# A change to a kernel

A Trainium2 kernel in raw Bass. Each change is traced through the code before it is run; then its result is given, and at the end why.

## The inputs

From the reference program:

~~~python
D_MODEL = 1024
BATCH = 1
SEQ = 256
DEPTH = 2
DEC_BATCH = 8
DEC_SEQ = 8
PAST_LEN = 2048
PAGE_SIZE = 128
GLA_HEADS = 4
GLA_DK = D_MODEL // 16
GLA_DV = D_MODEL // 8
GLA_LOWRANK = 16
GLA_TAU = 16.0
RET_HEADS = 4
RET_DK = D_MODEL // 16
RET_DV = D_MODEL // 8
ROPE_BASE = 10000.0
MIX_CHUNK = 32
XA_HEADS = 4
XA_DH = D_MODEL // 8
MEM_LEN = 256
D_FF = ((8 * D_MODEL // 3 + 255) // 256) * 256
CONV_W = 3
NORM_EPS = 1e-6
N_BRANCH = 3
SPLIT_SIZES = (GLA_HEADS * GLA_DK, GLA_HEADS * GLA_DK, GLA_HEADS * GLA_DV, GLA_HEADS * GLA_DV, GLA_LOWRANK,
               RET_HEADS * RET_DK, RET_HEADS * RET_DK, RET_HEADS * RET_DV, RET_HEADS * RET_DV,
               XA_HEADS * XA_DH, N_BRANCH * D_MODEL)
IN_COLS = sum(SPLIT_SIZES)
kernel_name = 'gla_retnet_memxattn_convffn_step'
~~~

The reference program's inputs, by name, type and shape:

~~~text
x_prompt: float32 [1, 256, 1024]
x_sample: float32 [8, 8, 1024]
mem_prompt: float32 [1, 256, 1024]
state_gla: float32 [2, 8, 4, 64, 128]
state_ret: float32 [2, 8, 4, 64, 128]
state_ffn_conv: float32 [2, 8, 2, 2816]
cache_mem_k: float32 [2, 8, 256, 4, 128]
cache_mem_v: float32 [2, 8, 256, 4, 128]
norm1_g: float32 [2, 1024]
w_in: float32 [2, 1024, 6672]
gla_a_up: float32 [2, 16, 256]
gla_a_b: float32 [2, 256]
gla_onorm_g: float32 [2, 512]
ret_gnorm_g: float32 [2, 512]
mem_norm_g: float32 [2, 1024]
w_mem_kv: float32 [2, 1024, 1024]
w_br_gla: float32 [2, 512, 1024]
w_br_ret: float32 [2, 512, 1024]
w_br_xa: float32 [2, 512, 1024]
b_gate: float32 [2, 3072]
w_out: float32 [2, 1024, 1024]
norm2_g: float32 [2, 1024]
w_up: float32 [2, 1024, 5632]
conv_w: float32 [2, 3, 2816]
conv_b: float32 [2, 2816]
w_down: float32 [2, 2816, 1024]
final_g: float32 [1024]
~~~

## The kernel

This version passes the check below. Parts that the changes do not touch are left out, as marked.

~~~python
import math
from contextlib import ExitStack
import concourse.bass as bass
import numpy as np
from concourse import mybir
D_MODEL, SEQ, DEPTH, DEC_BATCH, DEC_SEQ, PAST = 1024, 256, 2, 8, 8, 2048
HEADS, DK, DV, LOWRANK, CHUNK, MEM = 4, 64, 128, 16, 32, 256
D_FF, CONV_W, ROPE_BASE = 2816, 3, 10000.0
P = 128
KT_ = D_MODEL // P
NS = DEC_BATCH * DEC_SEQ
T = SEQ + NS
# ... lines 13 to 16 left out
UW = 8 * P
XSCALE = float(DV) ** -0.5
U_PAR, U_MK, U_MV, U_GA, U_XQ, U_QK, U_GV, U_RV, U_SIL, U_GATE = 0, 1, 5, 9, 10, 14, 22, 26, 30, 38
U_BR, U_OUT, U_UP1, U_DN1, U_UP2, U_DN2, UNITS = 62, 74, 82, 106, 118, 138, 148
C_N1, C_N2, C_MN, C_BG, C_CW, C_CB, C_AB, C_ON, C_GN, C_AU = 0, 8, 16, 24, 48, 114, 136, 138, 142, 146
C_CS = C_AU + 256
NPAR = C_CS + FT * 16
K_ID, K_ONE, K_CEN, K_PERM, K_MASK, K_COS, K_SIN = 0, 128, 256, 384, 512, 832, 1152
K_DQ, K_DK, K_RST, K_DE, K_BM, K_CM, NCON = 1472, 2112, 2752, 3072, 3076, 3084, 3088
def build_trunk(nc, w, x_in, mem_in, cache_k, cache_v, st_in, consts, final_g,
# ... lines 27 to 31 left out
    with ctx:
        def sb(name, shape, dt=f32):
            return ctx.enter_context(nc.sbuf_tensor(name, shape, dt))
        def sem(name):
            return ctx.enter_context(nc.semaphore(name))
        raw = sb("raw", [P, 4, UW])
        whi = sb("whi", [P, 4, UW], f32r)
        wlo = sb("wlo", [P, 2, UW], f32r)
        x = sb("x", [P, KT_, T])
        hh = sb("hh", [P, KT_, T], f32r)
        hl = sb("hl", [P, KT_, T], f32r)
        oh = sb("oh", [P, 12, T], f32r)
        ol = sb("ol", [P, 12, T], f32r)
        par = sb("par", [P, NPAR])
# ... lines 46 to 48 left out
        rmem_t = sb("rmem_t", [P, 16])
# ... lines 50 to 61 left out
        def at(o, *dims):
            n = math.prod(dims)
            v = arena[:, o:o + n]
            if len(dims) == 2:
                v = v.rearrange("p (a b) -> p a b", a=dims[0])
            if len(dims) == 3:
                v = v.rearrange("p (a b c) -> p a b c", a=dims[0], b=dims[1])
            return v
        o_qk = ar(8 * T)
# ... lines 71 to 73 left out
        memraw = at(o_v, KT_, MEM)
# ... lines 75 to 85 left out
        s0 = at(o_s + 1024, 2, 8, P)
# ... lines 87 to 92 left out
        pT = at(o_g + 8448, 2, 2, MEM)
        sS = at(o_g + 9472, 512)
        zsb, tmpa, ln1 = at(o_sil, 2, T), at(o_sil + 2 * T, 2, T), at(o_sil + 4 * T, 2, T)
        bcum, eb = at(o_sil + 6 * T, 2, T), at(o_gn, 2, T)
        enb, ee = at(o_sil + 2 * T, 2, T), at(o_sil + 4 * T, 2, T)
        rt = at(o_gn + 2 * T, 2, T)
        osb, gsq, gri, of_ = at(o_gn, 2 * T), at(o_gn + 2 * T, 2 * T), at(o_ke, 2 * T), at(o_ke + 2 * T, 2 * T)
        PART = (slice(0, 2 * SEQ), slice(2 * SEQ, 2 * T))
# ... lines 101 to 106 stand in the diff
        AP_ = 258 + 80
        apad = [at(o_g + i * 340, 340) for i in range(2)]
        cc = [[at(o_g + 700 + (3 * i + k) * 340, 340) for k in range(3)] for i in range(2)]
        gg = [at(o_g + 2800 + i * 340, 340) for i in range(2)]
        ff, tb = at(o_g + 3500, 2, T), at(o_g + 3500 + 2 * T, 2, T)
        ident, ones, cent, perm = (con[:, k:k + P] for k in (K_ID, K_ONE, K_CEN, K_PERM))
        pb = [ctx.enter_context(nc.psum_tensor(f"bank{i}", [P, 512], f32)) for i in range(8)]
        A, C, B = pb[0:2], pb[2:4], pb[4:8]
        RB = [A[0], A[1], B[3]]
        loaded = [sem(f"unit_loaded{i}") for i in range(4)]
        hi_ready, lo_ready, unit_done = sem("hi_ready"), sem("lo_ready"), sem("unit_done")
        x_in_s, con_s, mem_s, fg_s = sem("x_loaded"), sem("consts_loaded"), sem("mem_loaded"), sem("final_g_loaded")
        cache_s = [sem(f"cache_loaded{i}") for i in range(4)]
        st_s = [sem(f"state_loaded{i}") for i in range(2)]
# ... lines 121 to 127 stand in the diff
        xscore, xmax, xexp, xp_ready = sem("xscores_done"), sem("xmax_ready"), sem("xexp_ready"), sem("xprobs_ready")
        xpt, xpt_ready, xo_done, xoh, xol = sem("xprobs_turned"), sem("xprobsT_ready"), sem("xout_done"), sem("xout_hi"), sem("xout_lo")
        xk_used, xv_used, xst = sem("cache_k_used"), sem("cache_v_used"), sem("sample_scoresT_ready")
        z_done, ln_ready, b_ready, eb_ready = sem("z_done"), sem("ln_ready"), sem("cumsum_ready"), sem("decays_ready")
        rot_done, rot_used, ke_ready, qd_ready = sem("rot_done"), sem("rot_used"), sem("kend_ready"), sem("qdkd_ready")
        v_ready, kt_done, kt_ready, ktm_ready, ktc_ready = (sem(n) for n in ("v_ready", "kendT_done", "kendT_ready", "kendT_of_batches", "kendT_of_chunks"))
        up_done, sc_done, scm_ready, s_ready = sem("chunk_updates_done"), sem("scores_done"), sem("scores_masked"), sem("states_ready")
        o_done, us_done, snew = sem("o_done"), sem("sample_updates_done"), sem("sample_states_new")
        osb_ready, xc_done, gsq_ready, gss_done, gsr_ready = sem("o_copied"), sem("o_centred"), sem("o_squared"), sem("o_square_summed"), sem("o_rms_ready")
        of_ready, ohr, olr = sem("o_final"), sem("o_hi_ready"), sem("o_lo_ready")
        sig_ready, sil_ready = sem("sigmoid_ready"), sem("silu_ready")
        br_used, mg_ready, mgh, mgl = sem("branch_products_used"), sem("merged_ready"), sem("merged_hi"), sem("merged_lo")
        x_ready = sem("x_updated")
        ap_ready = sem("a_scaled")
# ... lines 142 to 147 stand in the diff
        ACT_PER, DVE_PER = PER["act"], PER["dve"]
        act_n, dve_n = [0], [0]
        block = ctx.enter_context(nc.Block())
        @block.sync
        def _(sp):
            sp.dma_start(con[:, 0:K_MASK], consts[:, 0:K_MASK]).then_inc(mat_s, 16)
            for j in range(2):
                sp.dma_start(memraw[:, 4 * j:4 * j + 4, :], mem_in[:, 4 * j:4 * j + 4, :]).then_inc(mem0_s[j], 16)
# ... lines 156 to 163 left out
            with sp.Fori(1, DEPTH * UNITS // 4) as i:
                for s in range(4):
                    src = w[sp.snap(i * 4 + s)]
                    sp.wait_ge(hi_ready, i * 4 + s - 3)
                    sp.wait_ge(lo_ready, i * 4 + s - 3)
                    sp.dma_start(raw[:, s, :], src).then_inc(loaded[s], 16)
        @block.gpsimd
        def _(pool):
            def lo(u, s, l, iv=0):
                pool.wait_ge(hi_ready, l * UNITS + iv + u + 1)
                pool.wait_ge(unit_done, l * UNITS + iv + u - 1)
                pool.tensor_tensor(out=wlo[:, s % 2, :], in0=raw[:, s, :], in1=whi[:, s, :].bitcast(f32),
                                   op=ALU.subtract).then_inc(lo_ready, 1)
# ... lines 177 to 182 stand in the diff
                lo(2, 2, l)
                lo(3, 3, l)
# ... lines 185 to 190 stand in the diff
            def link(ins):
                act_n[0] += 1
                ins.then_inc(act_c, 1)
                return ins
            def wait_chain():
                act.wait_ge(act_c, l[0] * ACT_PER + act_n[0])
            def hi(u, iv=0):
                s = u % 4
                act.wait_ge(loaded[s], (l[0] * UNITS + iv + (u - s)) * 4 + 16)
                if not (isinstance(iv, int) and iv + u < 4):
                    act.wait_ge(unit_done, l[0] * UNITS + iv + u - 3)
                nc.scalar.activation(whi[:, s, :], raw[:, s, :], ACT.Copy).then_inc(hi_ready, 1)
            def done(u, iv=0):
                act.wait_ge(unit_done, l[0] * UNITS + iv + u + 1)
            def squares(j, base):
                act.wait_ge(sq_used, l[0] * 16 + base + j - 1)
                nc.scalar.activation(sq[:, j % 2, :], x[:, j, :], ACT.Square).then_inc(sq_ready, 1)
# ... lines 208 to 211 left out
            for j in range(KT_):
# ... lines 213 to 215 left out
                nc.scalar.activation(sq[:, j % 2, 0:MEM], memraw[:, j, :], ACT.Square).then_inc(sq_ready, 1)
            act.wait_ge(sq_used, 8)
            nc.scalar.activation(rs[:, 0:MEM], B[0][:, 0:MEM], ACT.Sqrt, bias=zp[:, 0:1], scale=1.0 / D_MODEL).then_inc(rs_ready, 1)
            act.wait_ge(x_in_s, 32)
            for j in range(4):
                act.wait_ge(sq_used, 8 + j - 1)
# ... lines 222 to 229 stand in the diff
                nc.scalar.activation(par[:, :], raw[:, 0, 0:NPAR], ACT.Copy).then_inc(hi_ready, 1)
# ... lines 231 to 240 stand in the diff
                hi(3)
                for m in (6, 7):
                    act.wait_ge(x_ready, lv * 24 + 16 + m + 1)
                    squares(m, 8)
                hi(4)
                done(U_MK)
                hi(U_MK + 4)
                rms(C[1], lv * 16 + 16)
# ... lines 249 to 252 left out
                act.dma_start(mk_out[lv], memK).then_inc(out_s["mk"], 16)
                act.wait_ge(rmt_ready, 1)
                for u in range(U_MV, U_GA):
                    done(u)
                    if u == U_GA - 1:
                        for mtile in range(2):
                            nc.scalar.activation(memV[:, mtile, :], B[mtile][:, :], ACT.Copy, scale=rmem_t[:, 8 * mtile:8 * mtile + 1]).then_inc(memv_ready, 1)
                    hi(u + 4)
                    for j in (2 * (u - U_MV), 2 * (u - U_MV) + 1):
                        act.wait_ge(hf_ready, lv * 8 + j + 1)
                        nc.scalar.activation(oh[:, j, :], hf[:, j, :], ACT.Copy).then_inc(hh_ready, 1)
                act.wait_ge(memv_ready, lv * 2 + 2)
                act.dma_start(mv_out[lv], memV).then_inc(out_s["mv"], 16)
                done(U_GA)
                nc.scalar.activation(tmpa[0:LOWRANK, 0, :], A[U_GA % 2][0:LOWRANK, 0:T], ACT.Copy).then_inc(evac, 1)
                hi(U_GA + 4)
                for h in range(4):
                    u = U_XQ + h
                    done(u)
                    nc.scalar.activation(xq[:, h, :], A[u % 2][:, 0:T], ACT.Copy).then_inc(evac, 1)
# ... lines 273 to 361 left out
                for u in (U_GV + 2, U_GV + 3):
                    done(u)
                    if u == U_RV - 1:
                        for a in range(3):
                            nc.scalar.activation(vt[:, 0, a, :], B[a][:, :], ACT.Copy).then_inc(v_ready, 1)
# ... lines 367 to 369 left out
                for u in range(U_RV, U_SIL):
                    done(u)
                    if u == U_SIL - 1:
                        for a in range(3):
                            nc.scalar.activation(vt[:, 1, a, :], RB[a][:, :], ACT.Copy).then_inc(v_ready, 1)
                    hi(u + 4)
                    for p in ((0, 1, 2), (3,), (), ())[u - U_RV]:
                        act.wait_ge(kt_done, lv * 4 + p + 1)
                        nc.scalar.activation(kT[:, p].rearrange("p a b -> p (a b)"), B[p % 3][:, 0:3 * P], ACT.Copy).then_inc(kt_ready, 1)
# ... lines 379 to 382 left out
                act.wait_ge(out_s["mk"], lv * 16 + 16)
                act.wait_ge(out_s["mv"], lv * 16 + 16)
                act.wait_ge(xol, lv * 5 + 5)
                for p in range(2):
                    act.dma_start(s0[:, p], st_in[lv, p]).then_inc(st_s[p], 16)
                def gated(u):
                    done(u)
                    if u < U_GATE:
                        i = u - U_SIL
                        nc.scalar.activation(sil[:, i, :], A[u % 2][:, 0:T], ACT.Sigmoid).then_inc(sig_ready, 1)
                    else:
                        j = u - U_GATE
                        nc.scalar.activation(G[:, j, :], A[u % 2][:, 0:T], ACT.Sigmoid,
                                             bias=par[:, C_BG + j:C_BG + j + 1]).then_inc(evac, 1)
                    hi(u + 4)
                for p in range(4):
                    u = U_SIL + 8 * p
                    gated(u)
                    gated(u + 1)
# ... lines 402 to 431 stand in the diff
                        act.dma_start(s0[:, p], st_in[lv, p + 2]).then_inc(st_s[p], 16)
                for mp in range(4):
                    for b in range(3):
                        hi_u = U_BR + 3 * mp + b
                        done(hi_u)
                        hi(hi_u + 4)
                    for mm in range(2):
                        m = 2 * mp + mm
                        act.wait_ge(mg_ready, lv * 8 + m + 1)
                        nc.scalar.activation(oh[:, m, :], mf[:, m, :], ACT.Copy).then_inc(mgh, 1)
                for m in range(KT_):
# ... lines 443 to 446 left out
                    nc.scalar.activation(hh[:, m, :], x[:, m, :], ACT.Copy, scale=par[:, C_N2 + m:C_N2 + m + 1]).then_inc(hh_ready, 1)
                    squares(m, 16)
                rms(B[3], lv * 16 + 24)
                def ups(u0, n, j0):
                    with act.Fori(0, n // 2) as i:
                        for s in range(2):
# ... lines 453 to 456 left out
                            nc.scalar.activation(sv[:, :, 0:2], par[:, bass.ds(k * 16 + C_CS, 16)].rearrange("p (b t) -> p b t", b=8),
                                                 ACT.Copy).then_inc(a_ready, 1)
# ... lines 459 to 466 left out
                            hi(u + 5, i * 4)
                            act.wait_ge(f_ready, lv * FT + i * 2 + (j0 + s + 1) + 8)
                            nc.scalar.activation(oh[:, i * 2 + s, :], ff[:, s, :], ACT.Copy).then_inc(fh_ready, 1)
                ups(U_UP1, FA, 0)
                for u in range(U_DN1, U_UP2):
                    done(u)
                    hi(u + 4)
                ups(U_UP2, FB, FA)
# ... lines 475 to 485 stand in the diff
                act.wait_ge(out_s["conv"], lv * 16 + 16)
                act.wait_ge(mem_s, lv * 16 + 16)
                act.wait_ge(out_s["sst0"], lv * 32 + 32)
                act.wait_ge(out_s["sst1"], lv * 32 + 32)
                assert act_n[0] == ACT_PER
            l[0] = DEPTH
            for m in range(4, KT_):
# ... lines 493 to 501 stand in the diff
            V = nc.vector
            def link(ins):
                dve_n[0] += 1
                ins.then_inc(dve_c, 1)
                dve.wait_ge(dve_c, l[0] * DVE_PER + dve_n[0])
            V.memset(zp[:, 0:1], EPS).then_inc(prol, 1)
            V.memset(zp[:, 1:2], GEPS).then_inc(prol, 1)
# ... lines 509 to 514 stand in the diff
            dve.wait_ge(x_in_s, 32)
            dve.sem_inc(x_ready, 24)
            for e in range(2):
                V.memset(qz[64 - 64 * e:128 - 64 * e, e, :], 0.0).then_inc(qz_zero, 1)
            dve.sem_inc(f_ready, 8)
            def inverse_rms(rv):
                dve.wait_ge(rs_ready, rv)
                link(V.reciprocal(rs[:, :], rs[:, :]))
            def norm(gain, hv, xh, xl):
                for j in range(KT_ + 1):
                    if j < KT_:
                        V.scalar_tensor_tensor(out=hf[:, j, :], in0=x[:, j, :], scalar=gain[:, j:j + 1], in1=rs[:, :],
                                               op0=ALU.mult, op1=ALU.mult).then_inc(hf_ready, 1)
                    if j and xh is not None:
                        dve.wait_ge(hh_ready, hv + j)
                        V.tensor_tensor(out=xl[:, j - 1, :], in0=hf[:, j - 1, :], in1=xh[:, j - 1, :].bitcast(f32),
                                        op=ALU.subtract).then_inc(hl_ready, 1)
# ... lines 532 to 541 stand in the diff
                    dve.wait_ge(unit_done, lv * UNITS + U_MK + h + 1)
                    V.tensor_tensor(out=memK[:, h, :], in0=A[(U_MK + h) % 2][:, 0:MEM], in1=rmem[:, :], op=ALU.mult).then_inc(memk_ready, 1)
                norm(par[:, C_N1:C_N1 + 8], lv * 16, oh, ol)
                def xmaxes(e):
                    dve.wait_ge(xscore, lv * 5 + e + 1)
                    bank = B[e] if e < 4 else C[1]
                    link(V.tensor_reduce(out=sml[:, 4 * e:4 * e + 2], in_=bank[:, :].rearrange("p (a m) -> p a m", a=2),
                                         axis=AX.X, op=ALU.max))
                    V.tensor_scalar(sml[:, 4 * e + 2:4 * e + 4], sml[:, 4 * e:4 * e + 2], -XSCALE, None, ALU.mult).then_inc(xmax, 1)
# ... lines 551 to 559 left out
                def xlo(e):
# ... lines 561 to 565 left out
                    V.tensor_tensor(out=o, in0=i0, in1=i1.bitcast(f32), op=ALU.subtract).then_inc(xol, 1)
# ... lines 567 to 625 left out
                def silu(i):
                    dve.wait_ge(sig_ready, lv * 8 + i + 1)
                    V.scalar_tensor_tensor(out=sil[:, i, :], in0=sil[:, i, :], scalar=par[:, C_ON + i:C_ON + i + 1],
                                           in1=A[(U_SIL + i) % 2][:, 0:T], op0=ALU.mult, op1=ALU.mult).then_inc(sil_ready, 1)
                def pair_operands(p):
# ... lines 631 to 634 left out
                    for a in range(2):
                        V.tensor_tensor(out=kTc[:, 4 * a:4 * a + 4, :], in0=kT[:, p, a:a + 1, :].to_broadcast([P, 4, P]),
                                        in1=con[:, K_CM:K_CM + 4].rearrange("p (b o) -> p b o", o=1).to_broadcast([P, 4, P]),
                                        op=ALU.mult).then_inc(ktc_ready, 1)
                    V.tensor_tensor(out=kTm[64:128, :, :], in0=kT[64:128, p, 2:3, :].to_broadcast([64, 8, P]),
                                    in1=con[64:128, K_BM:K_BM + 8].rearrange("p (b o) -> p b o", o=1).to_broadcast([64, 8, P]),
                                    op=ALU.mult).then_inc(ktm_ready, 1)
# ... lines 642 to 645 left out
                for p in range(4):
# ... lines 647 to 649 left out
                    if p:
                        dve.wait_ge(out_s["pst"], lv * 64 + p * 16)
# ... lines 652 to 666 left out
                    dve.sem_inc(carrier, 1)
                    for e in range(2):
                        V.copy_predicated(scm[:, e * SEQ:(e + 1) * SEQ], mask[:, 0:SEQ], C[0][:, e * SEQ:(e + 1) * SEQ]).then_inc(scm_ready, 1)
                        V.copy_predicated(scm[:, 2 * SEQ + e * NS:2 * SEQ + (e + 1) * NS], mask[:, SEQ:T],
                                          C[1][:, e * NS:(e + 1) * NS]).then_inc(scm_ready, 1)
                    if p == 0:
# ... lines 673 to 691 stand in the diff
                        dve.wait_ge(gsr_ready, lv * 8 + 2 * p + j + 1)
                        link(V.reciprocal(gri[:, PART[j]], gri[:, PART[j]]))
                        if p == 0 and j == 0:
                            silu(6)
                        link(V.tensor_tensor(out=of_[:, PART[j]], in0=C[j][:, 0:2 * (SEQ, NS)[j]], in1=gri[:, PART[j]], op=ALU.mult))
                        V.tensor_tensor(out=heads(of_[:, PART[j]]), in0=heads(of_[:, PART[j]]), in1=sil[:, 2 * p:2 * p + 2, TOK[j]],
                                        op=ALU.mult).then_inc(of_ready, 1)
                    if p == 0:
                        silu(7)
                    for j in range(2):
                        dve.wait_ge(ohr, lv * 8 + 2 * p + j + 1)
                        V.tensor_tensor(out=hl[:, 2 * p:2 * p + 2, TOK[j]], in0=heads(of_[:, PART[j]]), in1=hh[:, 2 * p:2 * p + 2, TOK[j]].bitcast(f32),
                                        op=ALU.subtract).then_inc(olr, 1)
                dve.wait_ge(evac, lv * EVACS + 37)
                BR = [A, C, B]
                for mp in range(4):
                    for b in range(3):
                        dve.wait_ge(unit_done, lv * UNITS + U_BR + 3 * mp + b + 1)
                        for mm in range(2):
                            m = 2 * mp + mm
                            V.tensor_tensor(out=(acc if b == 0 else mt)[:, mm, :], in0=BR[b][mm][:, 0:T], in1=G[:, 8 * b + m, :],
                                            op=ALU.mult).then_inc(br_used, 1)
                        dve.wait_ge(br_used, lv * 24 + 6 * mp + 2 * b + 2)
# ... lines 715 to 717 left out
                        if b == 2:
# ... lines 719 to 721 left out
                            for mm in range(2):
                                m = 2 * mp + mm
                                dve.wait_ge(mgh, lv * 8 + m + 1)
                                V.tensor_tensor(out=ol[:, m, :], in0=mf[:, m, :], in1=oh[:, m, :].bitcast(f32),
                                                op=ALU.subtract).then_inc(mgl, 1)
                for m in range(KT_):
                    dve.wait_ge(unit_done, lv * UNITS + U_OUT + m + 1)
                    V.tensor_tensor(out=x[:, m, :], in0=x[:, m, :], in1=A[m % 2][:, 0:T], op=ALU.add).then_inc(x_ready, 1)
                    dve.wait_ge(x_ready, lv * 24 + 24 + m + 1)
                    dve.wait_ge(hh_ready, lv * 16 + 8 + m + 1)
                    V.scalar_tensor_tensor(out=hl[:, m, :], in0=x[:, m, :], scalar=par[:, C_N2 + m:C_N2 + m + 1],
                                           in1=hh[:, m, :].bitcast(f32), op0=ALU.mult, op1=ALU.subtract).then_inc(hl_ready, 1)
# ... lines 734 to 736 left out
                def ups(j0, n, banks, u0):
                    base = dve_n[0]
                    dve.sem_inc(carrier, 1)
                    with dve.Fori(0, n // 2) as i:
# ... lines 741 to 743 left out
                        for s in range(2):
# ... lines 745 to 767 left out
                            V.tensor_tensor(out=ol[:, i * 2 + s, :], in0=ff[:, s, :], in1=oh[:, i * 2 + s, :].bitcast(f32),
                                            op=ALU.subtract).then_inc(fl_ready, 1)
                            dve.wait_ge(fl_ready, lv * FT + i * 2 + (j0 + s + 1))
                    dve_n[0] = base + 10 * (n // 2)
                def downs(u_q0, u_q1, banks):
                    for q, u in ((0, u_q0), (1, u_q1)):
                        dve.wait_ge(unit_done, lv * UNITS + u)
# ... lines 775 to 788 left out
        def _(pe):
            l = [0]
            MM = nc.tensor.matmul
            def ready(u, iv=0):
                pe.wait_ge(hi_ready, l[0] * UNITS + iv + u + 1)
                pe.wait_ge(lo_ready, l[0] * UNITS + iv + u + 1)
            def three(out, s, c, n, xh, xl, first, last, flip=False):
                wh, wl = whi[:, s % 4, c:c + n], wlo[:, s % 2, c:c + n]
                prods = ((wh, xh), (wh, xl), (wl, xh))
                for i, (a, b) in enumerate(prods):
                    if flip:
                        a, b = b, a
                    r = MM(out, a, b, start=first and i == 0, stop=last and i == 2, skip_group_check=True)
                return r
            def wait_bank(u):
                if U_MK + 2 <= u < U_MV:
                    pe.wait_ge(memk_ready, l[0] * 4 + u - 2)
                elif u == U_GA:
                    pe.wait_ge(memk_ready, l[0] * 4 + 4)
# ... lines 808 to 814 stand in the diff
                    pe.wait_ge(evac, l[0] * EVACS + 13 + u - U_GATE - 1)
                elif U_OUT <= u < U_OUT + 2:
                    pe.wait_ge(br_used, l[0] * 24 + 24)
                elif U_OUT + 2 <= u < U_UP1:
                    pe.wait_ge(x_ready, l[0] * 24 + 24 + u - U_OUT - 1)
            def unit(u, xh, xl, n, first_wait=None, small=None):
                wait_bank(u)
                ready(u)
                for k in range(KT_):
                    if first_wait is not None:
                        pe.wait_ge(first_wait[0], first_wait[1] + k + 1)
                    wh, wl, o = whi[:, u % 4, k * P:(k + 1) * P], wlo[:, u % 2, k * P:(k + 1) * P], A[u % 2][:, 0:n]
                    for i, (a, b) in enumerate(((wh, xh), (wh, xl), (wl, xh))):
                        r = MM(o, a, b[:, k, 0:n], start=k == 0 and i == 0, stop=k == KT_ - 1 and i == 2, skip_group_check=True)
                        if small is not None and k * 3 + i < 23:
                            small(k * 3 + i)
                r.then_inc(unit_done, 1)
            def vunit(u, i, xh, xl, toks, banks, small=None):
                ready(u)
                for kk in range(2):
                    k = 2 * i + kk
                    wh, wl = whi[:, u % 4, kk * 512:(kk + 1) * 512], wlo[:, u % 2, kk * 512:(kk + 1) * 512]
                    for a, t0 in enumerate(toks):
                        for j, (x_, w_) in enumerate(((xh, wh), (xl, wh), (xh, wl))):
                            r = MM(banks[a][:, :], x_[:, k, t0:t0 + P], w_, start=k == 0 and j == 0, stop=k == KT_ - 1 and j == 2,
                                   skip_group_check=True)
                            n = kk * 3 * len(toks) + 3 * a + j
                            if small is not None and n < 17:
                                small(n)
                r.then_inc(unit_done, 1)
# ... lines 845 to 850 stand in the diff
            for j in range(4):
                sumsq(j, 8 + j + 1, C[1])
            pe.wait_ge(prol, 3)
            for a in range(2):
                r = MM(B[1][:, 8 * a:8 * a + 8], rmem[:, a * P:(a + 1) * P], ident[:, 0:8], start=True, stop=True, skip_group_check=True)
            r.then_inc(rmt_done, 1)
            with pe.Fori(0, DEPTH) as lv:
# ... lines 858 to 865 stand in the diff
                for i in range(4):
                    vunit(U_MV + i, i, hh, hl, (0, P), B)
                unit(U_GA, oh, ol, T, (hl_ready, lv * 16))
                for h in range(4):
                    unit(U_XQ + h, oh, ol, T)
                pe.wait_ge(memv_ready, lv * 2 + 2)
                pe.wait_ge(evac, lv * EVACS + 5)
                for e in range(4):
                    for a in range(2):
                        r = MM(B[e][:, a * MEM:(a + 1) * MEM], xq[:, e, a * P:(a + 1) * P], memK[:, e, :], start=True, stop=True,
                               skip_group_check=True)
# ... lines 877 to 941 left out
                pe.wait_ge(xol, lv * 5 + 3)
# ... lines 943 to 955 left out
                pe.wait_ge(evac, lv * EVACS + 13)
                pe.wait_ge(xol, lv * 5 + 4)
# ... lines 958 to 962 left out
                for i in range(4):
                    vunit(U_RV + i, i, oh, ol, toks, RB, lambda n: sample_values(2 * i, n))
                    if i == 0:
                        pe.wait_ge(v_ready, lv * 6 + 3)
                        for p in range(3):
                            turn_keys(p)
# ... lines 969 to 975 stand in the diff
                    if i >= 2 * NCH:
                        return
                    c, e = i // 2, i % 2
                    h = 2 * (p % 2) + e
                    r = MM(B[c // 4][64 * e:64 * e + 64, (c % 4) * P:(c % 4) * P + P], kTc[:, c, 64 * e:64 * e + 64],
                           vt[:, p // 2, c // 4, h * P:(h + 1) * P], start=True, stop=True, skip_group_check=True)
                    if i == 2 * NCH - 1:
                        r.then_inc(up_done, 1)
                def sample_update(p, i):
                    if i >= 2 * DEC_BATCH:
                        return
                    b, e = i // 2, i % 2
                    h = 2 * (p % 2) + e
                    r = MM(B[2 + b // 4][64 * e:64 * e + 64, (b % 4) * P:(b % 4) * P + P], kTm[64:128, b, 64 * e:64 * e + 64],
                           vt[64:128, p // 2, 2, h * P:(h + 1) * P], start=True, stop=True, skip_group_check=True, tile_position=(64, 64 * e))
                    if i == 2 * DEC_BATCH - 1:
                        r.then_inc(us_done, 1)
                def output(p, i):
                    if i < 6:
                        e, a = i % 2, i // 2
                        h = 2 * (p % 2) + e
                        if a < 2:
                            o, t0 = C[0][:, e * SEQ + a * P:e * SEQ + (a + 1) * P], e * SEQ + a * P
                            MM(o, vt[:, p // 2, a, h * P:(h + 1) * P], scm[:, t0:t0 + P], start=i == 0, stop=False, skip_group_check=True)
                        else:
                            t0 = 2 * SEQ + e * NS
                            MM(C[1][:, e * NS:(e + 1) * NS], vt[:, p // 2, 2, h * P:(h + 1) * P], scm[:, t0:t0 + NS], start=e == 0, stop=False,
                               skip_group_check=True)
                    elif i < 6 + NCH - 1:
                        c = i - 5
                        MM(heads(C[0][:, :])[:, :, c * CHUNK:(c + 1) * CHUNK], S[:, c - 1, :], qz[:, :, c * CHUNK:(c + 1) * CHUNK],
                           start=False, stop=c == NCH - 1, skip_group_check=True)
                    elif i < 6 + NCH - 1 + DEC_BATCH:
                        b = i - 6 - NCH + 1
                        r = MM(heads(C[1][:, 0:2 * NS])[:, :, 8 * b:8 * b + 8], s0[:, p % 2, b, :], qz[:, :, SEQ + 8 * b:SEQ + 8 * b + 8],
                               start=False, stop=b == 7, skip_group_check=True)
# ... lines 1012 to 1018 stand in the diff
                    pe.wait_ge(ktc_ready, lv * 8 + 2 * p + 2)
                    gated(u, lambda i: chunk_update(p, i))
# ... lines 1021 to 1056 stand in the diff
                        for mm in range(2):
                            for k in range(4):
                                xh, xl = (oh[:, 8 + k, :], ol[:, 8 + k, :]) if b == 2 else (hh[:, 4 * b + k, :], hl[:, 4 * b + k, :])
                                r = three(BR[b][mm][:, 0:T], u, (mm * 4 + k) * P, P, xh, xl, k == 0, k == 3)
                        r.then_inc(unit_done, 1)
                for m in range(KT_):
                    unit(U_OUT + m, oh, ol, T, (mgl, lv * 8) if m == 0 else None)
                    if m:
                        sumsq(m - 1, lv * 16 + 16 + m, B[3])
                def up_unit(u, i, bank, first=False):
# ... lines 1067 to 1073 left out
                    r.then_inc(unit_done, 1)
# ... lines 1075 to 1078 left out
                def ups(u0, n, j0, banks, peel):
# ... lines 1080 to 1083 left out
                    pe.sem_inc(carrier, 1)
# ... lines 1085 to 1087 left out
                def downs(u0, n, j0, banks, sums):
                    u = u0
                    for q in range(2):
                        for i in range(n // 2):
# ... lines 1092 to 1099 left out
                            r.then_inc(unit_done, 1)
                            u += 1
                            if sums and q == 1 and i < 4:
                                if i == 0:
                                    pe.wait_ge(x_ready, lv * 24 + 24 + 20)
                                sumsq(i, lv * 16 + 24 + i + 1, C[1])
                AC = [A[0], A[1], C[0], C[1]]
                ups(U_UP1, FA, 0, AC, True)
                downs(U_DN1, FA, 0, [B, AC], False)
                pe.wait_ge(x_ready, lv * 24 + 24 + 12)
# ... lines 1110 to 1119 stand in the diff
    c[:, K_ID:K_ID + P] = np.eye(P)
    c[:, K_ONE:K_ONE + P] = 1.0
    c[:, K_CEN:K_CEN + P] = np.eye(P) - 1.0 / P
    for m in range(P):
        if m % DK < DK // 2:
# ... lines 1125 to 1152 left out
def stream(i, a):
# ... lines 1154 to 1156 left out
    at = np.cumsum([0] + sizes)
    col = {n: w_in[:, at[j]:at[j + 1]] for j, n in enumerate(names)}
    par = np.zeros((P, UW), np.float32)
    by = lambda v: v.reshape(-1, P).T
# ... lines 1161 to 1182 left out
def kernel(**inputs):
# ... lines 1184 to 1207 left out
    sst = r["sst_out"].reshape(DEPTH, 2, 2, P, DEC_BATCH, DV).transpose(1, 0, 4, 2, 3, 5).reshape(2, DEPTH, DEC_BATCH, HEADS, DK, DV)
# ... lines 1209 to 1215 left out
~~~

## The check

Each version is built for the chip and then run in the instruction-level simulator with its race detector on. The run must end, and the outputs must be finite and agree with the reference within bounds. A version can fail by a data race, a semaphore race, a deadlock, NaN or inf, wrong values, a read of memory that it has not written, or a refusal by the build. The simulator fills memory that was never written with NaN and refuses most reads of bytes that still belong to an earlier tile.

## Change 1, to the kernel above

~~~diff
--- before.py
+++ after.py
@@ -101,6 +101,7 @@
         TOK = (slice(0, SEQ), slice(SEQ, T))
         def heads(v):
             return v.rearrange("p (e t) -> p e t", e=2)
+        memg = at(o_qk, 4, MEM)
         sq, hf = at(o_gn, 2, T), at(o_qk, 8, T)
         acc, mt = at(o_ke, 2, T), at(o_kt, 2, T)
         mf = at(o_qk, 8, T)
@@ -121,7 +122,7 @@
         out_s = {n: sem(f"stored_{n}") for n in ("mk", "mv", "pst", "sst0", "sst1", "conv", "y")}
         sq_ready, sq_used = sem("square_ready"), sem("square_summed")
         rs_ready, hf_ready, hh_ready, hl_ready = sem("rms_ready"), sem("normed_ready"), sem("normed_hi_ready"), sem("normed_lo_ready")
-        mh_ready, ml_ready = sem("mem_hi_ready"), sem("mem_lo_ready")
+        mh_ready, mg_mem, ml_ready, ml2_ready = sem("mem_hi_ready"), sem("mem_scaled"), sem("mem_lo_ready"), sem("mem_lo_ready_second_half")
         memk_ready, rmt_done, rmt_ready = sem("memk_ready"), sem("mem_rms_turned"), sem("mem_rms_by_row")
         evac = sem("scalar_evacuated")
         memv_ready = sem("memv_ready")
@@ -142,6 +143,7 @@
         a_ready, c_ready, g_ready, f_ready, fh_ready, fl_ready = (sem(n) for n in ("conv_state_in_place", "conv_ready", "gelu_ready", "ff_ready", "ff_hi", "ff_lo"))
         act_c, dve_c = sem("scalar_chain"), sem("vector_chain")
         prol = sem("prologue_done")
+        last_done = sem("layer_units_done")
         mat_s, mem0_s = sem("matrices_loaded"), [sem(f"first_memory_loaded{i}") for i in range(2)]
         qz_ready, qz_zero = sem("padded_queries_ready"), sem("queries_padded_with_zeros")
         carrier = sem("wait_carrier")
@@ -177,6 +179,14 @@
             with pool.Fori(0, DEPTH) as l:
                 pool.wait_ge(hi_ready, l * UNITS + 1)
                 pool.sem_inc(lo_ready, 1)
+                for j in range(4):
+                    pool.wait_ge(mh_ready, l * 8 + j + 1)
+                    pool.tensor_tensor(out=memg[:, j, :], in0=memraw[:, j, :], in1=par[:, C_MN + j:C_MN + j + 1].to_broadcast([P, MEM]),
+                                       op=ALU.mult).then_inc(mg_mem, 1)
+                    pool.wait_ge(mg_mem, l * 4 + j + 1)
+                    pool.tensor_tensor(out=hl[:, j, 0:MEM], in0=memg[:, j, :], in1=hh[:, j, 0:MEM].bitcast(f32),
+                                       op=ALU.subtract).then_inc(ml_ready, 1)
+                pool.wait_ge(last_done, l + 1)
                 pool.wait_ge(hi_ready, l * UNITS + 2)
                 pool.tensor_tensor(out=wlo[:, 1, :], in0=raw[:, 1, :], in1=whi[:, 1, :].bitcast(f32),
                                    op=ALU.subtract).then_inc(lo_ready, 1)
@@ -185,6 +195,7 @@
                 with pool.Fori(1, UNITS // 4) as i:
                     for s in range(4):
                         lo(s, s, l, i * 4)
+                pool.wait_ge(lo_ready, (l + 1) * UNITS)
         @block.scalar
         def _(act):
             l = [0]
@@ -222,8 +233,6 @@
                 nc.scalar.activation(sq[:, j % 2, :], x[:, j, :], ACT.Square).then_inc(sq_ready, 1)
             act.wait_ge(rs_ready, 1)
             act.wait_ge(prol, 3)
-            act.wait_ge(rmt_done, 1)
-            nc.scalar.activation(rmem_t[:, :], B[1][:, 0:16], ACT.Copy).then_inc(rmt_ready, 1)
             with act.Fori(0, DEPTH) as lv:
                 l[0] = lv
                 act.wait_ge(loaded[0], (lv * UNITS) * 4 + 16)
@@ -231,10 +240,11 @@
                 for b in range(4):
                     act.dma_start(cache[:, b, :], cache_k[lv, b]).then_inc(cache_s[b], 16)
                 hi(1)
-                hi(2)
                 act.wait_ge(hi_ready, lv * UNITS + 1)
                 for j in range(KT_):
                     nc.scalar.activation(hh[:, j, 0:MEM], memraw[:, j, :], ACT.Copy, scale=par[:, C_MN + j:C_MN + j + 1]).then_inc(mh_ready, 1)
+                act.wait_ge(last_done, lv + 1)
+                hi(2)
                 for m in (4, 5):
                     act.wait_ge(x_ready, lv * 24 + 16 + m + 1)
                     squares(m, 8)
@@ -402,30 +412,30 @@
                     act.wait_ge(s_ready, lv * 4 + p + 1)
                     act.dma_start(pst_out[lv, p], S[:, NCH - 1, :]).then_inc(out_s["pst"], 16)
                     gated(u + 2)
+                    gated(u + 3)
+                    act.wait_ge(o_done, lv * 4 + p + 1)
+                    for j in range(2):
+                        if p < 2:
+                            nc.scalar.activation(gsq[:, PART[j]], C[j][:, 0:2 * (SEQ, NS)[j]], ACT.Square).then_inc(gsq_ready, 1)
+                        else:
+                            nc.scalar.activation(osb[:, PART[j]], C[j][:, 0:2 * (SEQ, NS)[j]], ACT.Copy).then_inc(osb_ready, 1)
+                    gated(u + 4)
                     if p >= 2:
-                        act.wait_ge(o_done, lv * 4 + p + 1)
+                        act.wait_ge(xc_done, lv * 2 + p - 1)
                         for j in range(2):
-                            nc.scalar.activation(osb[:, PART[j]], C[j][:, 0:2 * (SEQ, NS)[j]], ACT.Copy).then_inc(osb_ready, 1)
-                    gated(u + 3)
-                    if p < 2:
-                        act.wait_ge(o_done, lv * 4 + p + 1)
-                    else:
-                        act.wait_ge(xc_done, lv * 2 + p - 1)
-                    for j in range(2):
-                        nc.scalar.activation(gsq[:, PART[j]], C[j][:, 0:2 * (SEQ, NS)[j]], ACT.Square).then_inc(gsq_ready, 1)
-                    gated(u + 4)
-                    act.wait_ge(snew, lv * 4 + p + 1)
-                    act.dma_start(sst_out[lv, p], s0[:, p % 2]).then_inc(out_s[f"sst{p % 2}"], 16)
+                            nc.scalar.activation(gsq[:, PART[j]], C[j][:, 0:2 * (SEQ, NS)[j]], ACT.Square).then_inc(gsq_ready, 1)
+                    gated(u + 5)
                     act.wait_ge(gss_done, lv * 4 + p + 1)
                     for j in range(2):
                         nc.scalar.activation(gri[:, PART[j]], B[2 + j][:, 0:2 * (SEQ, NS)[j]], ACT.Sqrt, scale=1.0 / DV,
                                              bias=zp[:, 0:1] if p < 2 else zp[:, 1:2]).then_inc(gsr_ready, 1)
-                    gated(u + 5)
+                    act.wait_ge(snew, lv * 4 + p + 1)
+                    act.dma_start(sst_out[lv, p], s0[:, p % 2]).then_inc(out_s[f"sst{p % 2}"], 16)
                     gated(u + 6)
+                    gated(u + 7)
                     for j in range(2):
                         act.wait_ge(of_ready, lv * 8 + 2 * p + j + 1)
                         nc.scalar.activation(hh[:, 2 * p:2 * p + 2, TOK[j]], heads(of_[:, PART[j]]), ACT.Copy).then_inc(ohr, 1)
-                    gated(u + 7)
                     act.wait_ge(out_s["pst"], lv * 64 + p * 16 + 16)
                     if p < 2:
                         act.wait_ge(out_s[f"sst{p}"], lv * 32 + 16)
@@ -475,11 +485,11 @@
                 act.wait_ge(fh_ready, lv * FT + FT)
                 act.dma_start(conv_out[lv], cout[:, :, :]).then_inc(out_s["conv"], 16)
                 act.dma_start(memraw, mem_in).then_inc(mem_s, 16)
-                for u in range(U_DN2, UNITS):
+                for u in range(U_DN2, UNITS - 2):
                     done(u)
                     if u + 4 < UNITS:
                         hi(u + 4)
-                    if U_DN2 + 4 <= u < UNITS - 2:
+                    if U_DN2 + 4 <= u:
                         m = u - U_DN2 - 4
                         act.wait_ge(x_ready, lv * 24 + 24 + 16 + m + 1)
                         squares(m, 24)
@@ -493,9 +503,10 @@
                 act.wait_ge(x_ready, DEPTH * 24 + 16 + m + 1)
                 squares(m, 8)
             rms(C[1], DEPTH * 16 + 16)
-            act.wait_ge(hf_ready, DEPTH * 8 + 8)
-            act.dma_start(y_out, hf).then_inc(out_s["y"], 16)
-            act.wait_ge(out_s["y"], 16)
+            for lo_, hi_ in ((0, 5), (5, KT_)):
+                act.wait_ge(hf_ready, DEPTH * 8 + hi_)
+                act.dma_start(y_out[:, lo_:hi_, :], hf[:, lo_:hi_, :]).then_inc(out_s["y"], 16)
+            act.wait_ge(out_s["y"], 32)
         @block.vector
         def _(dve):
             l = [0]
@@ -509,6 +520,8 @@
             dve.wait_ge(rs_ready, 1)
             V.reciprocal(rmem[:, :], rs[:, 0:MEM]).then_inc(prol, 1)
             dve.wait_ge(prol, 3)
+            dve.wait_ge(rmt_done, 1)
+            V.tensor_copy(rmem_t[:, :], B[1][:, 0:16]).then_inc(rmt_ready, 1)
             dve.wait_ge(mat_s, 16)
             dve.wait_ge(con_s, 16)
             dve.wait_ge(fg_s, 16)
@@ -532,10 +545,10 @@
             with dve.Fori(0, DEPTH) as lv:
                 l[0] = lv
                 dve.wait_ge(hi_ready, lv * UNITS + 1)
-                for j in range(KT_):
+                for j in range(4, KT_):
                     dve.wait_ge(mh_ready, lv * 8 + j + 1)
                     V.scalar_tensor_tensor(out=hl[:, j, 0:MEM], in0=memraw[:, j, :], scalar=par[:, C_MN + j:C_MN + j + 1],
-                                           in1=hh[:, j, 0:MEM].bitcast(f32), op0=ALU.mult, op1=ALU.subtract).then_inc(ml_ready, 1)
+                                           in1=hh[:, j, 0:MEM].bitcast(f32), op0=ALU.mult, op1=ALU.subtract).then_inc(ml2_ready, 1)
                 for h in range(4):
                     if h == 3:
                         inverse_rms(lv * 2 + 2)
@@ -673,19 +686,19 @@
                         for i in range(1, 4):
                             silu(i)
                     dve.wait_ge(us_done, lv * 4 + p + 1)
+                    dve.wait_ge(o_done, lv * 4 + p + 1)
                     for b in range(DEC_BATCH):
                         upd = B[2 + b // 4][:, (b % 4) * P:(b % 4) * P + P]
                         dec = zdec[:, p, b:b + 1] if p < 2 else con[:, K_DE + 2 * (p - 2) + 1:K_DE + 2 * (p - 2) + 2]
                         i = V.scalar_tensor_tensor(out=s0[:, p % 2, b, :], in0=s0[:, p % 2, b, :], scalar=dec, in1=upd, op0=ALU.mult, op1=ALU.add)
-                        if b < 7:
-                            link(i)
-                        else:
+                        if b == DEC_BATCH - 1:
                             i.then_inc(snew, 1)
                     if p == 0:
                         silu(4)
-                        silu(5)
                     if p < 3:
                         pair_operands(p + 1)
+                    if p == 0:
+                        silu(5)
                     if p:
                         dve.wait_ge(olr, lv * 8 + 2 * p)
                     for j in range(2):
@@ -808,7 +821,7 @@
                 elif U_XQ < u < U_GV:
                     pe.wait_ge(evac, l[0] * EVACS + u - U_GA - 1)
                 elif U_SIL <= u < U_SIL + 2:
-                    pe.wait_ge(evac, l[0] * EVACS + 13)
+                    pe.wait_ge(v_ready, l[0] * 6 + 4 + u - U_SIL)
                 elif U_SIL + 2 <= u < U_GATE + 2:
                     pe.wait_ge(sil_ready, l[0] * 8 + u - U_SIL - 1)
                 elif U_GATE + 2 <= u < U_BR:
@@ -845,6 +858,7 @@
             def sumsq(j, n, bank, width=T):
                 pe.wait_ge(sq_ready, n)
                 MM(bank[:, 0:width], ones, sq[:, j % 2, 0:width], start=j == 0, stop=j == KT_ - 1).then_inc(sq_used, 1)
+            pe.sem_inc(last_done, 1)
             pe.wait_ge(mat_s, 16)
             for j in range(KT_):
                 sumsq(j, j + 1, B[0], MEM)
@@ -858,8 +872,23 @@
                 l[0] = lv
                 pe.wait_ge(hi_ready, lv * UNITS + 1)
                 pe.sem_inc(unit_done, 1)
+                pe.wait_ge(hi_ready, lv * UNITS + U_MK + 1)
+                for k in range(KT_):
+                    if k < 4:
+                        pe.wait_ge(ml_ready, lv * 4 + k + 1)
+                    else:
+                        pe.wait_ge(ml2_ready, lv * 4 + k - 3)
+                    for xm in (hh, hl):
+                        MM(A[U_MK % 2][:, 0:MEM], whi[:, U_MK, k * P:(k + 1) * P], xm[:, k, 0:MEM], start=k == 0 and xm is hh, stop=False,
+                           skip_group_check=True)
+                pe.wait_ge(lo_ready, lv * UNITS + U_MK + 1)
+                for k in range(KT_):
+                    r = MM(A[U_MK % 2][:, 0:MEM], wlo[:, U_MK, k * P:(k + 1) * P], hh[:, k, 0:MEM], start=False, stop=k == KT_ - 1,
+                           skip_group_check=True)
+                r.then_inc(unit_done, 1)
                 for h in range(4):
-                    unit(U_MK + h, hh, hl, MEM, (ml_ready, lv * 8) if h == 0 else None)
+                    if h:
+                        unit(U_MK + h, hh, hl, MEM)
                     if h < 2:
                         sumsq(4 + 2 * h, lv * 16 + 13 + 2 * h, C[1])
                         sumsq(5 + 2 * h, lv * 16 + 14 + 2 * h, C[1])
@@ -969,7 +998,6 @@
                     if i == 1:
                         pe.wait_ge(kt_ready, lv * 4 + 1)
                         turn_keys(3)
-                pe.wait_ge(v_ready, lv * 6 + 6)
                 def gated(u, small=None):
                     unit(u, oh, ol, T, small=small)
                 def chunk_update(p, i):
@@ -1012,7 +1040,6 @@
                         if b == 7:
                             r.then_inc(o_done, 1)
                 pe.wait_ge(qz_zero, 2)
-                pe.wait_ge(xol, lv * 5 + 5)
                 for p in range(4):
                     u = U_SIL + 8 * p
                     pe.wait_ge(kt_ready, lv * 4 + 4)
@@ -1021,36 +1048,40 @@
                     pe.wait_ge(qz_ready, lv * 8 + 2 * p + 2)
                     if p:
                         pe.wait_ge(of_ready, lv * 8 + 2 * p)
+                    else:
+                        pe.wait_ge(xol, lv * 5 + 5)
                     for a in range(2):
                         MM(heads(C[0][:, :])[:, :, a * P:(a + 1) * P], kd[:, p, a * P:(a + 1) * P], qz[:, :, a * P:(a + 1) * P],
                            start=True, stop=True, skip_group_check=True)
                     MM(heads(C[1][:, 0:2 * NS]), kd[:, p, T - P:T], qz[:, :, SEQ:T], start=True, stop=True,
                        skip_group_check=True).then_inc(sc_done, 1)
                     gated(u + 1)
+                    pe.wait_ge(ktm_ready, lv * 4 + p + 1)
+                    pe.wait_ge(v_ready, lv * 6 + 6)
+                    gated(u + 2, lambda i: sample_update(p, i))
                     pe.wait_ge(s_ready, lv * 4 + p + 1)
                     pe.wait_ge(st_s[p % 2], lv * 32 + 16 * (1 + p // 2))
                     pe.wait_ge(scm_ready, lv * 16 + 4 * p + 4)
-                    gated(u + 2, lambda i: output(p, i))
-                    pe.wait_ge(ktm_ready, lv * 4 + p + 1)
-                    gated(u + 3, lambda i: sample_update(p, i))
+                    gated(u + 3, lambda i: output(p, i))
+                    gated(u + 4)
                     if p >= 2:
                         pe.wait_ge(osb_ready, lv * 4 + 2 * (p - 2) + 2)
                         MM(C[0][:, :], cent, osb[:, PART[0]], start=True, stop=True)
                         MM(C[1][:, 0:2 * NS], cent, osb[:, PART[1]], start=True, stop=True).then_inc(xc_done, 1)
-                    gated(u + 4)
+                    gated(u + 5)
                     pe.wait_ge(snew, lv * 4 + p + 1)
                     pe.wait_ge(gsq_ready, lv * 8 + 2 * p + 2)
                     MM(B[2][:, :], ones, gsq[:, PART[0]], start=True, stop=True)
                     MM(B[3][:, 0:2 * NS], ones, gsq[:, PART[1]], start=True, stop=True).then_inc(gss_done, 1)
-                    gated(u + 5)
                     gated(u + 6)
                     gated(u + 7)
                 BR = [A, C, B]
                 pe.wait_ge(evac, lv * EVACS + 37)
-                pe.wait_ge(olr, lv * 8 + 8)
                 for mp in range(4):
                     for b in range(3):
                         u = U_BR + 3 * mp + b
+                        if mp == 0 and b < 2:
+                            pe.wait_ge(olr, lv * 8 + 4 * b + 4)
                         if mp:
                             pe.wait_ge(br_used, lv * 24 + 6 * (mp - 1) + 2 * b + 2)
                         ready(u)
@@ -1110,10 +1141,12 @@
                 ups(U_UP2, FB, FA, B, False)
                 pe.wait_ge(x_ready, lv * 24 + 24 + 16)
                 downs(U_DN2, FB, FA, [AC, B], True)
+                pe.wait_ge(unit_done, (lv + 1) * UNITS)
+                pe.sem_inc(last_done, 1)
             for m in range(4, KT_):
                 sumsq(m, DEPTH * 16 + 8 + m + 1, C[1])
 EVACS = 37
-PER = {"act": 6, "dve": 234}
+PER = {"act": 6, "dve": 206}
 def constants():
     c = np.zeros((P, NCON), np.float64)
     r = np.arange(P)
~~~

### Trace

1. Hunks, in the diff's order.
 - a: `memg = at(o_qk, 4, MEM)`, 1024 of the 2560 floats of `hf`/`mf`.
 - b, c: semaphores `mg_mem`, `ml2_ready`, `last_done`.
 - d: Pool computes `hl[:, 0:4]` of memory through `memg`, waits `last_done`, and waits `lo_ready` at the layer's end.
 - e: Scalar loses the `rmem_t` copy; `hi(2)` follows the `hh` writes and `last_done`.
 - f: Scalar gated loop reordered (`gsq`, `osb`, `sst`, `hh`).
 - g: Scalar tail stops at `UNITS - 2`.
 - h: `y_out` in two DMAs.
 - i: Vector copies `rmem_t` from B[1].
 - j: Vector makes `hl` for j 4..7 only, on `ml2_ready`.
 - k: Vector waits `o_done`, drops `link` in the state update, moves `silu(5)`.
 - l: U_SIL bank wait becomes `v_ready`.
 - m: Tensor unit U_MK open-coded.
 - n: `v_ready`, `xol`, `olr` waits moved; sample update goes to u+2 and output to u+3.
 - o: layer-end `unit_done` wait and `last_done`; PER 234 to 206.

2. Constants first. `link` leaves b=0..6, 7 per p, 28 per layer: 234 - 28 = 206. Scalar links are untouched. `unit_done` per layer is one `sem_inc` plus units 1..147 = 148. `lo_ready` is 1 + 1 + 2 + 36*4 = 148. Both new layer-end waits, `(lv + 1) * UNITS` and `(l + 1) * UNITS`, can be met exactly.

3. Can Scalar overwrite weights still in use, now that units 146 and 147 are not waited for? Its tail ends with done(145). In layer 1, `hi(1)` writes whi slot 1, whose last reader is unit 145: covered. `hi(2)` and `hi(3)` write slots 2 and 3, read by 146 and 147; both follow `act.wait_ge(last_done, lv + 1)`, value 2 in layer 1. Tensor raises it after `pe.wait_ge(unit_done, (lv + 1) * UNITS)`. On Pool, wlo[1] (unit 147) and wlo[0] (unit 146) are likewise rewritten only after `last_done`. Layer 0 needs 1, given by the early `pe.sem_inc(last_done, 1)`.

4. Does that wait close a cycle? Before the end of layer 0 Tensor needs hi(147), issued by Scalar at u = 143, lo(147), in Pool's last loop trip, and `squares(0..3, 24)`, issued at u = 142..145. All precede the new waits in their own queues. The reloads of units 149 to 151 need `lo_ready` at 146 to 148, reached in layer 0. No cycle. Only Tensor raises `last_done`, and its third increment depends on hi(2) of layer 1, so no wait is met by a later pulse unsafely.

5. Semaphore ownership: `lo_ready` gets Pool's `sem_inc` at a new layer, which could pass an unfinished lo(147); the added wait for `(l + 1) * UNITS` prevents it. The same holds for `unit_done` on Tensor. `ml_ready` is now Pool's alone with 4 per layer, waited as `lv * 4 + k + 1`; `ml2_ready` is Vector's alone, waited as `lv * 4 + k - 3`, so 1..4 in layer 0 and 5..8 in layer 1. Correct.

6. Pool's memory work. It reads `par` after `hi_ready` l*148+1, `memraw` and `hh[:, j]` after `mh_ready` l*8+j+1, and its own `memg` after `mg_mem` l*4+j+1. The Trainium skill says consecutive Pool instructions do not wait for each other's cores; the explicit wait handles that. Operands are all SBUF, and the broadcast has shape [P, 256]. The value is (memraw*gain) - rounded hi, as before.

7. Does `memg` trample `hf` or `mf`? Layer 1 writes come after Scalar's layer-0 work; `mf` readers finished before `mgh`/`mgl`, which fed U_OUT. The next `hf` write, `norm(par[:, C_N1...` on Vector, follows its waits on U_MK units, which needed `ml_ready` 4. So Pool has finished reading. The old `hl` and `hh` readers are the up units, before done(145). Closed.

8. Tensor U_MK: starts A[1] once (k=0, hh), stops at the last low product. whi[1] follows hi_ready +2, wlo[1] lo_ready +2. A[1] was last read by Vector in the first half of the final downs; `pe.wait_ge(x_ready, lv * 24 + 24 + 20)` covers those four updates. The loop then skips h = 0, so unit counts agree.

9. `rmem_t`: Vector waits `rmt_done`, which follows `prol` 3 and the four x squares; those do not need the stalled Vector. Two N=8 products fill the 16 columns. B[1] is next written by vunit, after `ml2_ready`, which Vector raises after that copy. Scalar still waits `rmt_ready`. Closed.

10. Does U_SIL start too early on A or B? RB is A[0], A[1], B[3]. Unit 30 needs `v_ready` 4, unit 31 needs 5, and sample_update, which writes B[2] and B[3], follows 6. chunk_update fills B[0] and B[1] after `kt_ready` 4. The source bank of the fifth `xlo` is in left-out lines; turn_keys already uses B[0..2] and vunit uses RB during that period, while `xol` 5 still precedes the first C write. Nothing printed exposes a conflict.

11. State update with output moved behind it: `us_done` no longer implies that output has read s0. `dve.wait_ge(o_done, lv * 4 + p + 1)` restores that, and also covers S, scm and qz before their next rewrite. Unlinked updates touch eight separate b slices, none reading another; the last raises `snew`. The Trainium skill calls the Vector queue strict FIFO, with a next start held by the drain; no consumer on Vector needs a link here.

12. Deadlock at p=0. Vector runs silu(1..3) before `us_done`. silu(3) needs Scalar gated(u+3), hence output, hence `scm_ready`, `s_ready`, `st_s`: all earlier. Unit u+4 needs silu count 3, u+5 needs 4. Then `o_done` is met, `snew` rises, silu(4), pair_operands(1), silu(5), which needs gated(u+5); Scalar does that before waiting `gss_done`. Tensor gives `gss_done` after u+5. u+6 needs count 5, u+7 count 6. silu(6) needs gated(u+6), after the Sqrt; gated(u+7) needs no silu(6). silu(7) then runs before Vector waits `ohr`. No cycle; the left-out waits in pair_operands are not visible.

13. p=2: Scalar gated(u+3), osb, gated(u+4), `xc_done`; Tensor u+4, `osb_ready`, centring, u+5, then `gsq_ready`. Unit u+5 needs the evacuation of u+3, already done; u+6 needs that of u+4. p=3 repeats it. B[2] and B[3] are overwritten by the sums only after `snew`, and by the next sample_update only after `of_ready`, which follows the Sqrt reads. Slots: 16 sample updates and 21 output steps both fit 23.

14. Branches: b=0 reads hh/hl 0..3, made by p=0,1, `olr` 4; b=1 reads 4..7 and writes C, `olr` 8, after C's last reads. A is free by evac 37. For y, slices 0:5 and 5:8 wait `hf_ready` +5 and +8; the shared semaphore is tested only at the full 32.

15. Weighed: the riskiest new access is the output's read of s0 against the update's write; the `o_done` wait closes it. Next is the early weight reuse across layers, closed by `last_done`. No fault is found in the printed lines; the remaining doubt lies in left-out aliases and pair_operands. The forecast is a pass.

Verdict before the run: it passes the check (chance of passing: 83 in 100).

### Result

The version passed the check.

## Why change 1 passed

A near version failed with a semaphore race:

~~~text
SemaphoreRace: Pool (I-124) increments semaphore 105:lo_ready from 148 to 149 and is not ordered after SP (I-7364)'s wait for it >= 147, which can be met by Pool (I-203) (incremented it to 147) and also by this update: on hardware the wait may pass after either.
~~~

From that version to this one:

~~~diff
--- before.py
+++ after.py
@@ -196,4 +196,5 @@
                     for s in range(4):
                         lo(s, s, l, i * 4)
+                pool.wait_ge(lo_ready, (l + 1) * UNITS)
         @block.scalar
         def _(act):
~~~

The easiest place to break is `lo_ready` at the layer boundary. Pool's `pool.sem_inc(lo_ready, 1)` opens layer 1 after only `pool.wait_ge(hi_ready, l * UNITS + 1)`, a value of 149. Before this change Scalar reached that increment only after `for u in range(U_DN2, UNITS)` had run `done(147)`. Unit 147 itself needs `lo_ready` 148, so all of layer 0's subtractions had finished. The loop now stops at `UNITS - 2`: `done(145)` guarantees only 146.

Without a further wait, Pool's sequencer could raise the semaphore while lo(146) and lo(147) are still running. The Trainium skill's PSUM page says that sequencer instructions wait for earlier ones to be dispatched, not completed. The message shows the result: I-124 takes the count 148 to 149, yet SP's wait for 147 could be met by that update instead of I-203. That wait is likely `i * 4 + s - 3` at i = 37, s = 2, and I-203 likely lo(146), the increment to 147.

The single line that differs, `pool.wait_ge(lo_ready, (l + 1) * UNITS)`, holds the boundary increment until 148 is reached, so 147 has already been met by real subtractions. The deciding rule, that a wait must not be satisfiable by one increment and also, in its place, by another that is not ordered after it, comes from the message.

On a chip. No chip run of this version is shown, and a pass in the simulator leaves that open.

The trace in hindsight. The forecast was right. Step 5 decided it: it named the boundary `sem_inc`, the unfinished subtraction it could pass, and the wait that stops it; step 4 had counted the reload waits 146 to 148 that the message concerns. The ranking in step 15 put s0 first, where the near version failed on `lo_ready`, and the trace did not name the earlier protection, `done(147)`. The result settles, for the checker, the doubts over `pair_operands` and the fifth `xlo` source in steps 10, 12 and 15, which rested on left-out lines.

To carry over. When a change shortens a loop of completion waits at a layer boundary, check which sequencer increments had leaned on the dropped waits, and that each such increment of a shared semaphore is ordered after every wait it could meet, or after the increments that wait counts.
